# A change to a kernel

A Trainium2 kernel in Tile. Each change is traced through the code before it is run; then its result is given, and at the end why.

## The inputs

From the reference program:

~~~python
D_MODEL = 1024
BATCH = 1
SEQ = 1024
DEPTH = 1
N_META = 16
CONV_CH = 512
CONV_KERNEL = 31
RWKV_WIDTH = 512
RWKV_HEAD = 64
RWKV_HEADS = RWKV_WIDTH // RWKV_HEAD
RANK_W = 64
RANK_A = 64
RANK_G = 128
N_BRANCH = 2
SHIFT_TOTAL = 3 * RWKV_WIDTH + RANK_W + RANK_A + RANK_G
IN_SPLITS = [CONV_CH, 2 * CONV_CH, 2 * CONV_CH + SHIFT_TOTAL]
IN_TOTAL = 2 * CONV_CH + SHIFT_TOTAL + N_BRANCH * D_MODEL
RWKV_SPLITS = [RWKV_WIDTH, 2 * RWKV_WIDTH, 3 * RWKV_WIDTH, 3 * RWKV_WIDTH + RANK_W, 3 * RWKV_WIDTH + RANK_W + RANK_A]
PEER_HEADS = 8
PEER_NKEYS = 128
PEER_EXPERTS = PEER_NKEYS * PEER_NKEYS
PEER_DHALF = 128
PEER_TOPK = 16
TOK_BLOCK = 256
RMS_EPS = 1e-6
LN_EPS = 1e-5
GN_EPS = 64e-5
kernel_name = "hybrid_conformer_rwkv7_peer_block"
_drawn_inputs = setup_inputs
def setup_inputs(seed: int = 0) -> dict:
    key = jax.random.key(seed)
    ks = jax.random.split(key, 32)
    f32 = jnp.float32
    L = DEPTH
    D = D_MODEL
    def nrm(k, shape, s):
        return jax.random.normal(k, shape, f32) * s
    return {
        "x": nrm(ks[0], (BATCH, SEQ, D), 1.0),
        "meta_tokens": nrm(ks[1], (N_META, D), 1.0),
        "g_mix": 1.0 + nrm(ks[2], (L, D), 0.01),
        "w_in": nrm(ks[3], (L, D, IN_TOTAL), D ** -0.5),
        "conv_w": nrm(ks[4], (L, CONV_KERNEL, CONV_CH), CONV_KERNEL ** -0.5),
        "conv_b": nrm(ks[5], (L, CONV_CH), 0.01),
        "conv_ln_g": 1.0 + nrm(ks[6], (L, CONV_CH), 0.01),
        "conv_ln_b": nrm(ks[7], (L, CONV_CH), 0.01),
        "w_conv_out": nrm(ks[8], (L, CONV_CH, D), CONV_CH ** -0.5),
        "mu_shift": jax.random.uniform(ks[9], (L, SHIFT_TOTAL), f32),
        "w0": jax.random.uniform(ks[10], (L, RWKV_WIDTH), f32, -6.0, -1.0),
        "w_up": nrm(ks[11], (L, RANK_W, RWKV_WIDTH), 0.1 * RANK_W ** -0.5),
        "a0": nrm(ks[12], (L, RWKV_WIDTH), 0.1),
        "a_up": nrm(ks[13], (L, RANK_A, RWKV_WIDTH), 0.1 * RANK_A ** -0.5),
        "g_up": nrm(ks[14], (L, RANK_G, RWKV_WIDTH), RANK_G ** -0.5),
        "k_k": 0.85 + nrm(ks[15], (L, RWKV_WIDTH), 0.02),
        "k_a": 1.0 + nrm(ks[16], (L, RWKV_WIDTH), 0.02),
        "r_k": nrm(ks[17], (L, RWKV_HEADS, RWKV_HEAD), 0.1),
        "gn_g": 1.0 + nrm(ks[18], (L, RWKV_WIDTH), 0.01),
        "gn_b": nrm(ks[19], (L, RWKV_WIDTH), 0.01),
        "w_rwkv_out": nrm(ks[20], (L, RWKV_WIDTH, D), RWKV_WIDTH ** -0.5),
        "w_o": nrm(ks[21], (L, D, D), D ** -0.5),
        "g_ffn": 1.0 + nrm(ks[22], (L, D), 0.01),
        "w_q": nrm(ks[23], (L, D, PEER_HEADS * 2 * PEER_DHALF), D ** -0.5),
        "sub_keys": nrm(ks[24], (L, PEER_HEADS, 2, PEER_NKEYS, PEER_DHALF), PEER_DHALF ** -0.5),
        "expert_u": nrm(ks[25], (L, PEER_EXPERTS, D), D ** -0.5),
        "expert_v": nrm(ks[26], (L, PEER_EXPERTS, D), PEER_HEADS ** -0.5),
        "g_final": 1.0 + nrm(ks[27], (D,), 0.01),
    }
def setup_inputs(seed=0):
    import zlib
    import numpy as np
    out = dict(_drawn_inputs(seed))
    spreads = {}
    factors = {'g_mix': 3.775,
     'conv_b': 31.4,
     'conv_ln_g': 40.208,
     'conv_ln_b': 41.376,
     'w_up': 23.048,
     'a0': 2.683,
     'k_k': 32.952,
     'k_a': 3.892,
     'gn_g': 47.568,
     'gn_b': 46.296,
     'g_ffn': 26.328,
     'g_final': 38.767}
    for name, (base, spread) in spreads.items():
        noise = np.random.default_rng([zlib.crc32(name.encode()), seed]).standard_normal(out[name].shape)
        drawn = base * np.exp(spread * noise) if base else spread * noise
        out[name] = __import__('jax').numpy.asarray(drawn.astype(out[name].dtype))
    for name, factor in factors.items():
        out[name] = (out[name] * factor).astype(out[name].dtype)
    return out
~~~

## The kernel

This version passes the check below. Parts that the changes do not touch are left out, as marked.

~~~python
import math
from contextlib import ExitStack
import numpy as np
import concourse.bass as bass
import concourse.tile as tile
from concourse import mybir
F32 = mybir.dt.float32
F32R = mybir.dt.float32r
I32 = mybir.dt.int32
U32 = mybir.dt.uint32
AF = mybir.ActivationFunctionType
OP = mybir.AluOpType
AX = mybir.AxisListType
PSUM = bass.MemoryType.PSUM
DRAM = bass.MemoryType.DRAM
P = 128
D = 1024
NM = 16
S = 1024
T = NM + S
NCD = D // P
NCONV = 31
PADC = NCONV - 1 - NM
L = 64
DEC = math.exp(-0.5)
LEVELS = [16, 32]
GT = 32
NGT = 3
NDT = 8 - NGT
XD = 512 - P * NGT
WD = 512 + XD
DT = list(range(4, 8)) + list(range(NGT, 4))
NG, NQ, GB, NB = WD // GT, 512 // GT, 4, 4
NPRE = 16
LATER = -200000
V_GMIX, V_CB, V_LNG, V_LNB, V_MU = 0, 8, 12, 16, 20
V_W0, V_A0, V_KK, V_KA, V_RK = 34, 38, 42, 46, 50
V_GNG, V_GNB, V_GFFN, V_CW = 54, 58, 62, 70
NV = V_CW + 4 * NCONV
CAND = [(i, j) for i in range(16) for j in range(16) if (i + 1) * (j + 1) <= 16]
NCAND = len(CAND)
C_ID, C_BO, C_BOM, C_O512, C_IOTA = 0, 128, 256, 384, 512
NCP = 640
C_M3, C_LV, C_M16, C_S16, C_I16, C_SCAN = 640, 1024, 1280, 1408, 1536, 1792
WMAX = NM + 512
NC = C_SCAN + WMAX
def consts():
    c = np.zeros((P, NC), np.float32)
    i = np.arange(P)
    r, s = i[:, None], i[None, :]
    c[:, C_ID:C_ID + P] = r == s
    same = r // L == s // L
    st, inc = (r < s) & same, (r <= s) & same
    c[:, C_M3:C_M3 + 384] = np.concatenate([inc, st, inc], 1)
    def lvl(b):
        return (r // (2 * b) == s // (2 * b)) & ((r // b) % 2 == 1) & ((s // b) % 2 == 0)
    c[:, C_M16:C_M16 + P] = r // 16 == s // 16
    c[:, C_S16:C_S16 + P] = (r // 16 == s // 16) & (r < s)
# ... lines 59 to 67 left out
    m[NM::L] = 0
    c[:, C_SCAN:] = m[None]
    return c
def prepare(i):
    f = lambda n: np.asarray(i[n], np.float32)
    col = lambda a: a.reshape(-1, P).T
    def tiled(w):
        k, n = w.shape
        return np.ascontiguousarray(w.reshape(k // P, P, n // P, P).transpose(2, 1, 0, 3))
    vecs = np.concatenate(
        [col(f(n).reshape(-1)) for n in
         ("g_mix", "conv_b", "conv_ln_g", "conv_ln_b", "mu_shift", "w0", "a0", "k_k", "k_a",
          "r_k", "gn_g", "gn_b", "g_ffn")]
        + [f("conv_w")[0].T.reshape(4, P, NCONV).transpose(1, 0, 2).reshape(P, 4 * NCONV)], 1)
    return {
        "x": f("x")[0],
        "meta": f("meta_tokens"),
# ... lines 85 to 98 left out
def body(tc, a, out, dbg=None):
    nc = tc.nc
    V, A, G, PE, SY = nc.vector, nc.scalar, nc.gpsimd, nc.tensor, nc.sync
    dbg = dbg or {}
    def pool(es, name, bufs=1, space=None, side=None):
        kw = {}
        if space is not None:
            kw["space"] = space
        if side is not None:
            kw["side"] = side
        return es.enter_context(tc.tile_pool(name=name, bufs=bufs, reuse_waits="tile", **kw))
    top = ExitStack()
    cp = pool(top, "cp")
    dr = pool(top, "dr", space=DRAM)
    wps, nraw = ExitStack(), [2]
    wp = [pool(wps, "wp0", 2, side="right")]
    zps = pool(top, "zps", 2, PSUM)
    vec = cp.tile([P, NV], F32, name="vec")
    cst = cp.tile([P, NCP], F32, name="cst")
    hb = []
    def load_x(tile_, t0):
        for t in range(4):
            SY.dma_start(tile_[:, t], a["x"][(t0 + t) * P:(t0 + t + 1) * P])
    def residual(hf):
        hp = pool(top, f"hb{hf}", side="right" if hf else None)
        h = hp.tile([P, 4, D], F32, name=f"hbuf{hf}")
        load_x(h, 4 * hf)
        hb.extend(h[:, t] for t in range(4))
        idx.append(hp.tile([P, 4, P], I32, name=f"idx{hf}"))
        gate.append(hp.tile([P, 4, P], F32, name=f"gate{hf}"))
        if hf == 0:
            coef.append(hp.tile([P, P], F32, name="coef"))
    idx, gate, coef = [], [], []
    hist = cp.tile([P, 4, NCONV - 1], F32, name="hist")
    carry = cp.tile([P, 4, P], F32, name="carry")
    si = [0] * 4
    ident = cst[:, C_ID:C_ID + P]
    iota = cst[:, C_IOTA:C_IOTA + P]
    vc = lambda o, k=0: vec[:, o + k:o + k + 1]
    G.memset(carry, 0.0)
    zr = [dr.tile([P, 1 + T], F32, name=f"zr{j}") for j in range(14)]
    xg = [dr.tile([P, D], F32, name=f"xg{j}") for j in range(4)]
    gd = dr.tile([NG, P, P, GT], F32, name="gd")
    sga = [[dr.tile([P, 512], F32, name=f"sga{j}_{h}") for h in range(2)] for j in range(16)]
    sil = [[dr.tile([P, 512], F32, name=f"sil{j}_{h}") for h in range(2)] for j in range(4)]
    ogd = [[dr.tile([P, 512], F32, name=f"ogd{j}_{h}") for h in range(2)] for j in range(4)]
    def rstd(sp, ss, n, scale, eps, name):
        m = sp.tile([P, n], F32, name=f"{name}m", tag="rs_m")
        V.tensor_scalar(m, ss, scale, eps, op0=OP.mult, op1=OP.add)
        q = sp.tile([P, n], F32, name=f"{name}q", tag="rs_q")
        A.activation(q, m, AF.Sqrt)
        r = sp.tile([P, n], F32, name=f"{name}r", tag="rs_r")
        V.reciprocal(r, q)
        V.tensor_mul(q, r, r)
        V.scalar_tensor_tensor(q, q, -0.5, m, op0=OP.mult, op1=OP.mult)
        V.scalar_tensor_tensor(r, q, 1.5, r, op0=OP.add, op1=OP.mult)
        return r
    def rsqrt(y, m, t):
        A.activation(y, m, AF.Ln)
        A.activation(y, y, AF.Exp, scale=-0.5)
        A.activation(t, y, AF.Square)
        V.scalar_tensor_tensor(t, t, -0.5, m, op0=OP.mult, op1=OP.mult)
        V.scalar_tensor_tensor(y, t, 1.5, y, op0=OP.add, op1=OP.mult)
    def split(hi, lo, src, eng=G):
        A.activation(hi, src, AF.Copy)
        eng.tensor_sub(lo, src, hi.bitcast(F32))
    def mm3(ps, whi, wlo, xhi, xlo, first, last):
        PE.matmul(ps, whi, xhi, start=first, stop=False)
        PE.matmul(ps, whi, xlo, start=False, stop=False)
        PE.matmul(ps, wlo, xhi, start=False, stop=last)
    def wtile(src, name):
        raw = wp[0].tile([P, NCD, P], F32, name=name + "r", tag="wraw", bufs=nraw[0])
        SY.dma_start(raw, src)
        hi = wp[0].tile([P, NCD, P], F32R, name=name + "h", tag="whi")
        lo = wp[0].tile([P, NCD, P], F32R, name=name + "l", tag="wlo")
        split(hi, lo, raw)
        return raw, hi, lo
    def project(hf, es, between):
        off = NM if hf == 0 else 0
        W = off + 512
        side = "right" if hf else None
        hn = pool(es, f"hn{hf}", side=side)
        hhi = hn.tile([P, NCD, W], F32R, name="hhi")
        hlo = hn.tile([P, NCD, W], F32R, name="hlo")
        hmf = hn.tile([P, NCD, NM], F32, name="hmf") if off else None
        with ExitStack() as e2:
            xp = pool(e2, f"xp{hf}", side=side)
            xs = xp.tile([P, 4, D], F32, name="xs")
            load_x(xs, 4 * hf)
# ... lines 188 to 190 left out
            ss = xp.tile([P, 5], F32, name="ss")
            V.memset(ss[:, 4:5], 1.0)
            if off:
                xm = xp.tile([NM, D], F32, name="xm")
                SY.dma_start(xm, a["meta"])
                sq = xp.tile([P, D], F32, name="sq", bufs=2)
                A.activation(sq[:NM], xm, AF.Square, accum_out=ss[:NM, 4:5])
            for i in range(4):
                sq = xp.tile([P, D], F32, name="sq", bufs=2)
# ... lines 200 to 205 left out
            for c in range(NCD):
                g = vc(V_GMIX, c)
                if off:
                    pt = zps.tile([P, 512], F32, name="zp")
                    PE.transpose(pt[:, :NM], xm[:, c * P:(c + 1) * P], ident[:NM, :NM])
                    V.tensor_scalar_mul(hmf[:, c], pt[:, :NM], g)
                pt = zps.tile([P, 512], F32, name="zp")
# ... lines 213 to 217 left out
        def zmain(hi, lo):
            ps = zps.tile([P, 512], F32, name="zp")
            for c in range(NCD):
                mm3(ps, hi[:, c], lo[:, c], hhi[:, c, off:], hlo[:, c, off:], c == 0, c == NCD - 1)
            return ps
        with ExitStack() as e2:
            cv = pool(e2, f"cv{hf}", side=side)
            def zmeta(raw):
                ps = zps.tile([P, 512], F32, name="zp")[:, :NM]
                for c in range(NCD):
                    PE.matmul(ps, raw[:, c], hmf[:, c], start=c == 0, stop=c == NCD - 1)
                return ps
            def rwkv_inputs():
                for j in [12, 13] + [x for h in range(4) for x in (4 + h, h, 8 + h)]:
                    raw, hi, lo = wtile(a["w_in"][8 + j], "wr")
                    z = cv.tile([P, 1 + WMAX], F32, name="z", bufs=2)
# ... lines 234 to 246 left out
            cy = cv.tile([P, 4, 512], F32, name="cy")
            H = NCONV - 1
            nu = 4 if hf else 1
            lps = pool(e2, f"lps{hf}", 1, PSUM) if hf else zps
            def gated(ct):
                u = cv.tile([P, H + 512], F32, name="u", bufs=nu)
                sg = cv.tile([P, WMAX], F32, name="sg", bufs=min(nu, 2))
# ... lines 254 to 268 left out
                if off:
                    G.tensor_copy(hist[:, ct], u[:, 512:])
                return u
            def taps(us):
                for j in range(NCONV):
                    for ct, u in us:
                        cw = vc(V_CW + ct * NCONV, j)
                        if j == 0:
                            V.tensor_scalar(cy[:, ct], u[:, 0:512], cw, vc(V_CB, ct), op0=OP.mult, op1=OP.add)
                        else:
                            V.scalar_tensor_tensor(cy[:, ct], u[:, j:j + 512], cw, cy[:, ct], op0=OP.mult, op1=OP.add)
            def gates(j0, j1):
                for j in range(j0, j1):
                    _, hi, lo = wtile(a["w_in"][22 + j], "wb")
                    sb = cv.tile([P, 512], F32, name="sb", bufs=min(nu, 2))
                    A.activation(sb, zmain(hi, lo), AF.Sigmoid)
                    A.dma_start(sga[j][hf], sb)
# ... lines 286 to 297 left out
            pm = lps.tile([P, 512], F32, name="zp")
            for ct in range(4):
                PE.matmul(pm, cst[:, C_O512:C_O512 + P], cy[:, ct], start=ct == 0, stop=ct == 3)
            for ct in range(4):
                V.tensor_sub(cy[:, ct], cy[:, ct], pm)
            pv = lps.tile([P, 512], F32, name="zp")
            for ct in range(4):
                q = cv.tile([P, 512], F32, name="lq", tag="z", bufs=2)
                A.activation(q, cy[:, ct], AF.Square)
                PE.matmul(pv, cst[:, C_O512:C_O512 + P], q, start=ct == 0, stop=ct == 3)
            vm = cv.tile([P, 512], F32, name="lq", tag="z", bufs=2)
            V.tensor_scalar_add(vm, pv, 1e-5)
            rv = cv.tile([P, 512], F32, name="lr", tag="sb", bufs=min(nu, 2))
            vt = cv.tile([P, 512], F32, name="lq", tag="z", bufs=2)
# ... lines 312 to 316 left out
    def rwkv(hf, es):
        off = NM if hf == 0 else 0
        W = off + 512
        rw = pool(es, f"rw{hf}")
        pk = pool(es, f"pk{hf}", 2)
        pps = pool(es, f"pps{hf}", 1, PSUM)
        bps = pool(es, f"bps{hf}", 2, PSUM)
        cps = pool(es, f"cps{hf}", 2 if off else 3, PSUM)
        tps = pool(es, f"tps{hf}", 1, PSUM) if off else zps
        rcs = rw.tile([P, NC - NCP], F32, name="rcs")
        SY.dma_start(rcs, a["cst"][:, NCP:])
        scan = rcs[:, C_SCAN - NCP + NM - off:C_SCAN - NCP + NM - off + W]
        nb, nt, nm = 3, 2, 4 if off else 6
        COLS = ([(0, NM)] if off else []) + [(off, 512)]
        def shifted(j, o):
            z = rw.tile([P, 1 + W], F32, name="zin", tag="zin", bufs=2)
            SY.dma_start(z, zr[j][:, 0:1 + W] if off else zr[j][:, WMAX:])
            d = rw.tile([P, W], F32, name="zd", tag="tmp", bufs=3)
            G.tensor_sub(d, z[:, :W], z[:, 1:])
            V.scalar_tensor_tensor(o, d, vc(V_MU, j), z[:, 1:], op0=OP.mult, op1=OP.add)
        omka = rw.tile([P, 4], F32, name="omka")
        V.tensor_scalar(omka, vec[:, V_KA:V_KA + 4], -1.0, 1.0, op0=OP.mult, op1=OP.add)
        sts_all = {}
        lwa = rw.tile([P, W], F32, name="lwa")
        shifted(12, lwa)
        A.activation(lwa[:64], lwa[:64], AF.Tanh)
        lg = rw.tile([P, W], F32, name="lg")
        shifted(13, lg)
        A.activation(lg, lg, AF.Sigmoid)
        def prepare_pair(hp):
            fs = slice(hp * P, (hp + 1) * P)
            lora = rw.tile([P, P], F32, name="lora", bufs=1)
            SY.dma_start(lora, a["lora"][:, fs])
            w_s = rw.tile([P, W], F32, name="w_s", bufs=nt)
            a_s = rw.tile([P, W], F32, name="a_s", bufs=nb)
            for t0, n in COLS:
                ps = pps.tile([P, 512], F32, name="pp")
                PE.matmul(ps[:, :n], lora[:64], lwa[:64, t0:t0 + n], start=True, stop=True)
                A.activation(w_s[:, t0:t0 + n], ps[:, :n], AF.Sigmoid, bias=vc(V_W0, hp))
                ps = pps.tile([P, 512], F32, name="pp")
                PE.matmul(ps[:, :n], lora[64:], lwa[64:, t0:t0 + n], start=True, stop=True)
                A.activation(a_s[:, t0:t0 + n], ps[:, :n], AF.Sigmoid, bias=vc(V_A0, hp))
            kr = rw.tile([P, 2, W], F32, name="kr", bufs=nb)
            kt = rw.tile([P, W], F32, name="kt", bufs=nb)
            kk, r, k = kr[:, 0], kr[:, 1], kt
            shifted(4 + hp, k)
            cs = rw.tile([P, W], F32, name="cs", bufs=nt)
# ... lines 364 to 366 left out
            q = rw.tile([P, W], F32, name="q", tag="tmp", bufs=3)
            A.activation(q, kk, AF.Square)
            gi = rw.tile([P, W], F32, name="gi", bufs=nt)
# ... lines 370 to 372 left out
            gl = rw.tile([P, 9], F32, name="gl", bufs=nb)
# ... lines 374 to 376 left out
            m = rw.tile([P, W], F32, name="m", tag="tmp", bufs=3)
            for t0, n in COLS:
                ps = pps.tile([P, 512], F32, name="pp")
                PE.matmul(ps[:, :n], cst[:, C_BO:C_BO + P], q[:, t0:t0 + n], start=True, stop=True)
                V.tensor_scalar_max(m[:, t0:t0 + n], ps[:, :n], 1e-24)
            rn = rw.tile([P, W], F32, name="rn", tag="tmp", bufs=3)
            rsqrt(rn, m, q)
            V.tensor_mul(kk, kk, rn)
            t2 = rw.tile([P, W], F32, name="t2", tag="tmp", bufs=3)
# ... lines 386 to 391 left out
            v = rw.tile([P, W], F32, name="v", bufs=2 if off else 3)
            shifted(8 + hp, v)
            t3 = rw.tile([P, W], F32, name="t3", tag="tmp", bufs=3)
# ... lines 395 to 397 left out
            rko = rw.tile([P, P], F32, name="rko", bufs=1)
            V.tensor_scalar_mul(rko, cst[:, C_BO:C_BO + P], vc(V_RK, hp))
            bon = rw.tile([P, 512], F32, name="bon", bufs=2)
            def bonus():
                ps = pps.tile([P, 512], F32, name="pp")
                PE.matmul(ps, rko, t3[:, off:], start=True, stop=True)
                V.tensor_mul(bon, ps, v[:, off:])
            return kr, a_s, kt, v, gl, bon, bonus
        def span(p):
            return (0, NM) if p == 0 else (off + P * ((p - 1) % 4), P)
        def products(kr, bt, comp, compm):
            m16 = rcs[:, C_S16 - NCP:C_S16 + P - NCP]
            for h in range(2):
                hs = slice(64 * h, 64 * h + 64)
                if off:
                    pa = pps.tile([P, 512], F32, name="pp")[:NM, :NM]
                    PE.matmul(pa, bt[hs, :NM], kr[hs, 0, :NM], start=True, stop=True)
                    V.tensor_mul(compm[:, h], pa, m16[:NM, :NM])
                pa = pps.tile([P, 4, P], F32, name="pp")
# ... lines 417 to 419 left out
                d = pk.tile([P, 4, P], F32, name="dg", bufs=1)
                V.tensor_mul(d, pa, m16[:, None].to_broadcast([P, 4, P]))
                V.tensor_reduce(comp[:, :, h], d.rearrange("p q (b j) -> p q j b", j=16), axis=AX.X, op=OP.add)
        def invert(hp, comp, compm):
            nb = 66 if off else 64
            uc = dr.tile([66, 256], F32, name=f"uc{hf}_{hp}")
            SY.dma_start(uc[:64].rearrange("(x b) (i j) -> (b i) x j", b=8, i=16), comp.rearrange("p q h j -> p (q h) j"))
            if off:
                SY.dma_start(uc[64:].rearrange("h (i j) -> i h j", i=16), compm[:NM])
            u = pk.tile([66, 16, 16], F32, name="iu", bufs=1)
            SY.dma_start(u[:nb].rearrange("p i j -> p (i j)"), uc[:nb])
            z = pk.tile([66, 2, 16, 16], F32, name="iz", bufs=1)
            tmp = z[:, 1].rearrange("p i j -> p (i j)")
            G.tensor_copy(z[:nb, 0].rearrange("p i j -> p (i j)"), rcs[:nb, C_I16 - NCP:C_I16 + 256 - NCP])
            for j in range(15, 0, -1):
                w = 16 - j
                t = tmp[:nb, :j * w].rearrange("p (i c) -> p i c", i=j)
                G.tensor_mul(t, u[:nb, :j, j:j + 1].to_broadcast([nb, j, w]), z[:nb, 0, j:j + 1, j:].to_broadcast([nb, j, w]))
                G.tensor_sub(z[:nb, 0, :j, j:], z[:nb, 0, :j, j:], t)
            G.tensor_copy(z[:nb, 1], z[:nb, 0].rearrange("p i j -> p j i"))
            zo = dr.tile([2, 66, 256], F32, name=f"zo{hf}_{hp}")
            SY.dma_start(zo[:, :nb].rearrange("z p x -> p z x"), z[:nb].rearrange("p z i j -> p z (i j)"))
            zc = pk.tile([P, 2, 8, 16], F32, name="zc", bufs=2)
            for k in range(2):
                SY.dma_start(zc[:, k], zo[k, :64].rearrange("(x b) (i j) -> (b i) x j", b=8, i=16))
            zm = None
            if off:
                zm = pk.tile([NM, 2, 2, 16], F32, name="zm")
                for k in range(2):
                    SY.dma_start(zm[:, k], zo[k, 64:].rearrange("h (i j) -> i h j", i=16))
            return zc, zm
        def block(ps_, kr, bt, kt, v, gl, zc, zm):
            N, n = len(ps_), span(ps_[0])[1]
            spans = [slice(span(p)[0], span(p)[0] + n) for p in ps_]
            msk = rcs[:n, C_M3 - NCP:C_M3 + 384 - NCP].rearrange("p (x t) -> p x t", x=3)[:, :, :n]
            tm, m = [], []
            for ts in spans:
                ps = bps.tile([P, 4, P], F32, name="bp")
                for x, src in enumerate((kr[:, 0, ts], bt[:, ts], kt[:, ts], v[:, ts])):
                    PE.transpose(ps[:n, x], src, ident)
                t_ = pk.tile([P, 4, P], F32, name="tm", bufs=nm)
                A.activation(t_[:n], ps[:n], AF.Copy)
                tm.append(t_)
            for ts in spans:
                m_ = pk.tile([P, 2, 3, n], F32, name="am", tag="am" if n == P else "am0", bufs=nm if n == P else 1)
                for h in range(2):
                    hs = slice(64 * h, 64 * h + 64)
                    pa = bps.tile([P, 4, P], F32, name="bp")
                    PE.matmul(pa[:n, 0, :n], bt[hs, ts], kr[hs, 1, ts], start=True, stop=True)
                    PE.matmul(pa[:n, 1:3, :n], kt[hs, ts], kr[hs, :, ts], start=True, stop=True)
                    V.tensor_mul(m_[:n, h], pa[:n, :3, :n], msk)
                m.append(m_)
            zt = pk.tile([P, 4 * N, n], F32, name="zt", tag="zt" if n == P else "zt0", bufs=2)
            if n < P:
                G.tensor_copy(zt[:n], zm.rearrange("p z h j -> p (z h) j"))
            else:
                q = 2 * ((ps_[0] - 1) % 4)
                m16 = rcs[:, C_M16 - NCP:C_M16 + P - NCP].rearrange("p (o b j) -> p o b j", o=1, j=16).to_broadcast([P, 2 * N, 8, 16])
                for k in range(2):
                    G.tensor_mul(zt[:, 2 * N * k:2 * N * k + 2 * N].rearrange("p h (b j) -> p h b j", j=16),
                                 zc[:, k, q:q + 2 * N, None, :].to_broadcast([P, 2 * N, 8, 16]), m16)
            if n == P:
                al = pk.tile([P, 2, N, 2, P], F32, name="al", bufs=1 if off else 2)
                lm = rcs[:, C_LV - NCP:C_LV + 256 - NCP].rearrange("p (o x t) -> p o x t", o=1, x=2).to_broadcast([P, N, 2, P])
                for h in range(2):
                    hs = slice(64 * h, 64 * h + 64)
                    pn = bps.tile([P, N, P], F32, name="bp")
                    for x, ts in enumerate(spans):
                        PE.matmul(pn[:, x], kr[hs, 0, ts], bt[hs, ts], start=True, stop=True)
                    V.tensor_mul(al[:, h], pn[:, :, None, :].to_broadcast([P, N, 2, P]), lm)
            px = cps.tile([P, N, P], F32, name="cp_")
            for x in range(N):
                for h in range(2):
                    hs = slice(64 * h, 64 * h + 64)
                    PE.matmul(px[:n, x, hs], m[x][:n, h, 1], tm[x][:n, 3, hs], start=True, stop=True)
            x0 = pk.tile([P, N, P], F32, name="x0")
            A.activation(x0[:n], px[:n], AF.Copy)
            for kx in range(2 if n == P else 0):
                py = cps.tile([P, 2 * N, P], F32, name="cp_")
# ... lines 499 to 501 left out
                y = pk.tile([P, 2 * N, P], F32, name="y", bufs=1 if off else 2)
                A.activation(y, py, AF.Copy)
                pz = cps.tile([P, 2 * N, P], F32, name="cp_")
# ... lines 505 to 507 left out
                if kx == 0:
                    pt = cps.tile([P, 2 * N, P], F32, name="cp_")
# ... lines 510 to 512 left out
            pw = cps.tile([P, N, P], F32, name="cp_")
            for x in range(N):
                for h in range(2):
                    hs = slice(64 * h, 64 * h + 64)
                    PE.matmul(pw[hs, x, :n], tm[x][:n, 0, hs], zt[:n, 2 * x + h], start=True, stop=True)
            nw = pk.tile([P, N, P], F32, name="nw")
            A.activation(nw[:, :, :n], pw[:, :, :n], AF.Copy, scale=-1.0)
            pw = cps.tile([P, N, P], F32, name="cp_")
            for x in range(N):
                for h in range(2):
                    hs = slice(64 * h, 64 * h + 64)
                    PE.matmul(pw[:n, x, hs], zt[:n, 2 * x + h], x0[:n, x, hs], start=True, stop=True)
            npp = pk.tile([P, N, P], F32, name="npp")
            A.activation(npp[:n], pw[:n], AF.Copy, scale=-1.0)
            return [(m[x], tm[x], nw[:, x], npp[:, x], kr, gl) for x in range(N)]
        def chain(hp, p, oT, m, tm, nw, npp, kr, gl):
            t0, n = span(p)
            u = pk.tile([P, P], F32, name="u")
            sts = []
            for c in range(max(1, n // L)):
                ln = min(L, n)
                rs = slice(L * c, L * c + ln)
                ci = 0 if p == 0 else 2 * ((p - 1) % 4) + c + 1
                g = gl[:, ci:ci + 1]
                st, sn = sts_all[hp][si[hp] % 3], sts_all[hp][(si[hp] + 1) % 3]
                si[hp] += 1
                pu = tps.tile([P, 512], F32, name="tp_" if off else "zp")[:, :P]
                PE.matmul(pu[rs], ident[:n, rs], npp[:n], start=True, stop=False)
                PE.matmul(pu[rs], nw[:, rs], st, start=False, stop=True)
                A.activation(u[rs], pu[rs], AF.Copy)
                pss = tps.tile([P, 512], F32, name="tp_" if off else "zp")[:, :P]
                PE.matmul(pss, ident, st, start=True, stop=False)
                PE.matmul(pss, tm[rs, 2], tm[rs, 3], start=False, stop=False)
                PE.matmul(pss, tm[rs, 1], u[rs], start=False, stop=True)
                sts.append(st)
                for h in range(2):
                    hs = slice(64 * h, 64 * h + 64)
                    A.activation(sn[hs, hs], pss[hs, hs], AF.Copy, scale=g[hs])
            if p == 0:
                return
            po = tps.tile([P, 512], F32, name="tp_" if off else "zp")[:, :P]
            for h in range(2):
                hs = slice(64 * h, 64 * h + 64)
                PE.matmul(po[hs], tm[:, 3, hs], m[:, h, 2], start=True, stop=False)
                PE.matmul(po[hs], u[:, hs], m[:, h, 0], start=False, stop=False)
            for c in range(2):
                rs = slice(L * c, L * c + L)
                PE.matmul(po[:, rs], sts[c], kr[:, 1, t0 + L * c:t0 + L * c + L], start=False, stop=c == 1)
            A.activation(oT[:, t0 - off:t0 - off + P], po, AF.Copy)
        def finish(hp, oT, bon):
            fs = slice(hp * P, (hp + 1) * P)
            pm = bps.tile([P, 512], F32, name="bp")
            PE.matmul(pm, cst[:, C_BOM:C_BOM + P], oT, start=True, stop=True)
            o = rw.tile([P, W], F32, name="o", tag="tmp", bufs=3)[:, :512]
            V.tensor_sub(o, oT, pm)
            q2 = rw.tile([P, W], F32, name="q2", tag="tmp", bufs=3)[:, :512]
            A.activation(q2, o, AF.Square)
            pv = bps.tile([P, 512], F32, name="bp")
            PE.matmul(pv, cst[:, C_BOM:C_BOM + P], q2, start=True, stop=True)
            m = rw.tile([P, W], F32, name="m", tag="tmp", bufs=3)[:, :512]
            V.tensor_scalar_add(m, pv, 64e-5)
            rv = oT
            rsqrt(rv, m, q2)
            V.tensor_mul(o, o, rv)
            A.activation(o, o, AF.Identity, scale=vc(V_GNG, hp), bias=vc(V_GNB, hp))
            G.tensor_add(o, o, bon)
            gup = rw.tile([P, P], F32, name="gup")
            SY.dma_start(gup, a["g_up"][:, fs])
            pg = bps.tile([P, 512], F32, name="bp")
            PE.matmul(pg, gup, lg[:, off:], start=True, stop=True)
            V.tensor_mul(o, o, pg)
            SY.dma_start(ogd[hp][hf], o)
            if "og" in dbg:
                SY.dma_start(dbg["og"][hp][:, 512 * hf:512 * hf + 512], o)
        packs = ([0] if off else []) + [4 * hf + 1 + q for q in range(4)]
        def start(hp):
            kr, bt, kt, v, gl, bon, bonus = prepare_pair(hp)
            comp = pk.tile([P, 4, 2, 16], F32, name="comp", bufs=2)
            compm = pk.tile([NM, 2, 16], F32, name="compm", bufs=1) if off else None
            products(kr, bt, comp, compm)
            inv = invert(hp, comp, compm)
            bonus()
            return (kr, bt, kt, v, gl), bon, inv
        ready, oTs, bons = {}, {}, {}
        def close(held):
            hp, p, b_ = held
            chain(hp, p, oTs[hp], *b_)
            if p == packs[-1]:
                if off:
                    G.tensor_copy(carry[:, hp], sts_all[hp][si[hp] % 3])
                finish(hp, oTs[hp], bons[hp])
        def begin(hp):
            ins, bons[hp], inv = start(hp)
            ready[hp] = ins + inv
            sts_all[hp] = [rw.tile([P, P], F32, name=f"st{hp}_{k}", tag="st", bufs=6) for k in range(3)]
            si[hp] = 0
            G.tensor_copy(sts_all[hp][0], carry[:, hp])
            for k in (1, 2):
                G.memset(sts_all[hp][k], 0.0)
            oTs[hp] = rw.tile([P, 512], F32, name="oT", bufs=2)
        runs = ([[0]] if off else []) + [[4 * hf + 1, 4 * hf + 2], [4 * hf + 3, 4 * hf + 4]]
        begin(0)
        held = []
        for hp in range(4):
            for ps_ in runs:
                if ps_ is runs[0] and hp < 3:
                    begin(hp + 1)
                new = [(hp, p, b_) for p, b_ in zip(ps_, block(ps_, *ready[hp]))]
                for x in held:
                    close(x)
                held = new
        for x in held:
            close(x)
    def top16(v, i, s):
        V.max(v[:, 0:8], s)
        V.max_index(i[:, 0:8], v[:, 0:8], s)
        V.match_replace(s, v[:, 0:8], s, -3.0e38)
        V.max(v[:, 8:16], s)
        V.max_index(i[:, 8:16], v[:, 8:16], s)
    def route(tp, hf, hq, tv, ti):
        tf = tp.tile([P, 4, 4, 16], F32, name="tf")
        V.tensor_copy(tf, ti)
        V.tensor_scalar_mul(tf[:, :, 0::2], tf[:, :, 0::2], 128.0)
        cand = tp.tile([P, 4, 2, NCAND], F32, name="cand")
        e50 = tp.tile([P, 4, 2, NCAND], F32, name="e50")
# ... lines 638 to 645 left out
        bv_ = tp.tile([P, 4, 2, 16], F32, name="bv")
        bi = tp.tile([P, 4, 2, 16], U32, name="bi")
# ... lines 648 to 650 left out
        bf = tp.tile([P, 4, 2, 16], F32, name="bf")
        V.tensor_copy(bf, bi)
        ef = tp.tile([P, 4, 2, 16], F32, name="ef")
        for t in range(4):
            for h in range(2):
                oh = tp.tile([P, 16, NCAND], F32, name="oh", bufs=2)
                V.tensor_tensor(oh, bf[:, t, h, :, None].to_broadcast([P, 16, NCAND]),
                                iota[:, None, :NCAND].to_broadcast([P, 16, NCAND]), op=OP.is_equal)
                G.tensor_mul(oh, oh, e50[:, t, h:h + 1].to_broadcast([P, 16, NCAND]))
                V.tensor_reduce(ef[:, t, h], oh, axis=AX.X, op=OP.add)
# ... lines 661 to 664 left out
        sm = tp.tile([P, 4, 2], F32, name="sm")
        V.tensor_reduce(sm, bf, axis=AX.X, op=OP.add)
        V.reciprocal(sm, sm)
        V.tensor_mul(gate[hf][:, :, sl].rearrange("p t (h k) -> p t h k", h=2), bf, sm[:, :, :, None].to_broadcast([P, 4, 2, 16]))
    def mix_and_route(hf, es, xt):
        side = "right" if hf else None
        tp = pool(es, f"tp{hf}", 1, side=side)
        sp = pool(es, f"sp{hf}", 1, side=side)
        if xt is None:
            xt = pool(es, f"xt{hf}")
        mp = pool(es, f"mp{hf}", side=side)
        acc_ = pool(es, f"ac{hf}", 4, PSUM)
        sps = pool(es, f"sps{hf}", 2, PSUM)
        def loaded(src, name, tag):
            t = mp.tile([P, 2, 4, 512], F32R, name=name, tag=tag)
            for c in range(4):
                o = sp.tile([P, 512], F32, name="ld", bufs=3)
                SY.dma_start(o, src[c][hf])
                split(t[:, 0, c], t[:, 1, c], o)
            return t
        s2 = loaded(sil, "s2", "s2")
        o2 = loaded(ogd, "o2", "o2")
        m2 = xt.tile([P, 2, 8, 512], F32R, name="m2", tag="xt")
        for m in range(8):
            _, hi, lo = wtile(a["w_cr"][m], "wc")
            pa = acc_.tile([P, 512], F32, name="acc")
            for c in range(4):
                mm3(pa, hi[:, c], lo[:, c], s2[:, 0, c], s2[:, 1, c], c == 0, c == 3)
            ga = sp.tile([P, 512], F32, name="ga", tag="ld", bufs=3)
            SY.dma_start(ga, sga[m][hf])
            V.tensor_mul(ga, pa, ga)
            pb = acc_.tile([P, 512], F32, name="acc")
            for c in range(4):
                mm3(pb, hi[:, 4 + c], lo[:, 4 + c], o2[:, 0, c], o2[:, 1, c], c == 0, c == 3)
            gb = sp.tile([P, 512], F32, name="gb", tag="ld", bufs=3)
# ... lines 700 to 705 left out
        for n in range(2):
            ns = slice(512 * n, 512 * n + 512)
            acc = [acc_.tile([P, 512], F32, name="acc") for _ in range(4)]
# ... lines 709 to 717 left out
        gfb = mp.tile([P, D], F32, name="gfb", tag="o2")
        SY.dma_start(gfb, a["g_ffn"].to_broadcast([P, D]))
        ss = sp.tile([P, 4], F32, name="ss2")
        xn = mp.tile([P, 4, D], F32, name="xn", tag="s2")
# ... lines 722 to 728 left out
        x2 = xt.tile([P, 2, 8, 512], F32R, name="x2", tag="xt")
        for c in range(NCD):
            pt = acc_.tile([P, 512], F32, name="acc")
# ... lines 732 to 735 left out
        subk = mp.tile([P, 16, P], F32, name="subk", tag="o2") if hf else sp.tile([P, 16, P], F32, name="subk")
        SY.dma_start(subk, a["subk"])
        for m in range(16):
            _, hi, lo = wtile(a["w_q"][m], "wq")
            ps = acc_.tile([P, 512], F32, name="acc")
            for c in range(NCD):
                mm3(ps, hi[:, c], lo[:, c], x2[:, 0, c], x2[:, 1, c], c == 0, c == NCD - 1)
            q = sp.tile([P, 512], F32, name="qT", tag="ld", bufs=3)
            A.activation(q, ps, AF.Copy)
            p2 = sps.tile([P, 4, P], F32, name="sc")
            for t in range(4):
                PE.matmul(p2[:, t], q[:, t * P:(t + 1) * P], subk[:, m], start=True, stop=True)
            sc = sp.tile([P, 4, P], F32, name="sc_s", bufs=3 if hf else 6)
            A.activation(sc, p2, AF.Copy)
            if m % 4 == 0:
                tv = tp.tile([P, 4, 4, 16], F32, name="tv", bufs=2)
                ti = tp.tile([P, 4, 4, 16], U32, name="ti", bufs=2)
# ... lines 753 to 756 left out
        if "e" in dbg:
            for t in range(4):
                SY.dma_start(dbg["e"][4 * hf + t], idx[hf][:, t])
                SY.dma_start(dbg["gate"][4 * hf + t], gate[hf][:, t])
                SY.dma_start(dbg["h2"][4 * hf + t], hb[4 * hf + t])
        return x2
    def gather_rows(gp, tiles, nrow):
        GR = 1
        for tt in tiles:
            xn = gp.tile([P, D], F32, name="xng")
            SY.dma_start(xn, xg[tt])
            act = gp.tile([P, P], F32, name="act", bufs=2)
            y = hb[tt]
            held = []
            def add(js, rows_):
                for j, row in zip(js, rows_):
                    V.scalar_tensor_tensor(y, row[:, 1], act[:, j:j + 1], y, op0=OP.mult, op1=OP.add)
            for j0 in range(0, P, GR):
                js, rows_ = range(j0, j0 + GR), []
                for j in js:
                    row = gp.tile([P, 2, D], F32, name="row", bufs=nrow)
                    G.indirect_dma_start(out=row.rearrange("p a d -> p (a d)"), out_offset=None, in_=a["euv"],
                                         in_offset=bass.IndirectOffsetOnAxis(ap=idx[0][:, tt, j:j + 1], axis=0))
                    V.scalar_tensor_tensor(row[:, 0], row[:, 0], 1.0, xn, op0=OP.mult, op1=OP.mult, accum_out=act[:, j:j + 1])
                    rows_.append(row)
                sl = slice(j0, j0 + GR)
                A.activation(act[:, sl], act[:, sl], AF.Gelu)
                if held:
                    add(*held.pop())
                V.tensor_mul(act[:, sl], act[:, sl], gate[0][:, tt, sl])
                held.append((js, rows_))
                yield
            add(*held.pop())
    def gather_coefs(gp, tt, nrow):
        xn = gp.tile([P, D], F32, name="xng")
        SY.dma_start(xn, xg[tt])
        act = gp.tile([P, P], F32, name="act", bufs=2)
        twice = gp.tile([P, P], I32, name="twice")
        V.tensor_single_scalar(twice, idx[0][:, tt], 1, op=OP.logical_shift_left)
        for j in range(P):
            row = gp.tile([P, 2, D], F32, name="row", bufs=nrow)
            G.indirect_dma_start(out=row[:, 0], out_offset=None, in_=a["euv"].rearrange("e (k d) -> (e k) d", k=2),
                                 in_offset=bass.IndirectOffsetOnAxis(ap=twice[:, j:j + 1], axis=0))
            V.scalar_tensor_tensor(row[:, 0], row[:, 0], 1.0, xn, op0=OP.mult, op1=OP.mult, accum_out=act[:, j:j + 1])
# ... lines 801 to 803 left out
    def final(sp, tt, nrow):
        y = hb[tt]
        ss = sp.tile([P, 1], F32, name="ssf")
        q = sp.tile([P, D], F32, name="sqf", tag="xng")
        A.activation(q, y, AF.Square, accum_out=ss)
        r = rstd(sp, ss, 1, 1.0 / D, 1e-6, "rf")
        gq = sp.tile([P, 2, D], F32, name="gq", tag="row", bufs=nrow)
        SY.dma_start(gq[:, 0], a["g_fin"].to_broadcast([P, D]))
        V.scalar_tensor_tensor(q, y, r, gq[:, 0], op0=OP.mult, op1=OP.mult)
        SY.dma_start(out[tt * P:(tt + 1) * P], q)
    def spread_gates(es):
        sb = pool(es, "sg_", 2, side="right")
        ps_ = pool(es, "sgp", 2, PSUM)
        for s_, tt in enumerate(DT):
            hf, tl = divmod(tt, 4)
            src = []
            for k in range(3):
                f = sb.tile([P, P], F32, name="gsrc", tag="gsrc")
                if k < 2:
                    ii = sb.tile([P, P], I32, name="gint", tag="gint")
# ... lines 824 to 828 left out
                pt = ps_.tile([P, P], F32, name="gtp")
                PE.transpose(pt, f, ident)
                ft = sb.tile([P, P], F32, name=f"gT{k}")
                A.activation(ft, pt, AF.Copy)
                src.append(ft)
            neg = []
            for k in (0, 2):
                nt = sb.tile([P, P], F32, name=f"ng{k}")
                V.tensor_scalar_mul(nt, src[k], -1.0)
                neg.append(nt)
            for g in range(P // GT):
                gt = sb.tile([P, P, GT], F32, name="gt")
                for q in range(GT // 4):
                    pg = ps_.tile([P, 4, P], F32, name="pg", bufs=3)
                    t0 = GT * g + 4 * q
                    o2 = sb.tile([P, 4, P], F32, name="o2h", bufs=3)
                    V.tensor_tensor(o2, src[1][:, t0:t0 + 4, None].to_broadcast([P, 4, P]),
                                    iota[:, None, :].to_broadcast([P, 4, P]), op=OP.is_equal)
                    o1 = sb.tile([P, 4, P], F32, name="o1h", bufs=3)
                    for x in range(4):
                        t = t0 + x
                        if x == 3 and hf:
                            A.activation(o1[:, x], iota, AF.Abs, bias=neg[0][:, t:t + 1])
                            A.activation(o1[:, x], o1[:, x], AF.Relu, scale=neg[1][:, t:t + 1], bias=src[2][:, t:t + 1])
                        else:
                            (G if x >= 2 else V).tensor_scalar(o1[:, x], iota, src[0][:, t:t + 1], src[2][:, t:t + 1],
                                                               op0=OP.is_equal, op1=OP.mult)
                        PE.matmul(pg[:, x], o2[:, x], o1[:, x], start=True, stop=True)
                    A.activation(gt[:, :, 4 * q:4 * q + 4].rearrange("p i t -> p t i"), pg, AF.Copy)
                SY.dma_start(gd[P // GT * s_ + g], gt)
    def u_stage(b, g1, x2):
        _, hi, lo = wtile(a["eut"][b], "u")
        pu = zps.tile([P, 512], F32, name="zp")
        for c in range(NCD):
            mm3(pu, hi[:, c], lo[:, c], x2[:, 0, c], x2[:, 1, c], c == 0, c == NCD - 1)
        A.activation(g1, pu, AF.Gelu)
    def dense(es, x2, early, more):
        vb = pool(es, "vb", 2, side="right")
        cb = pool(es, "cb", side="right")
        yps = pool(es, "yps", 6, PSUM)
        gtile, rows = None, iter(())
        for g0 in range(0, P, NB):
            if g0 == len(early):
# ... lines 872 to 874 left out
            for b in blks:
                if b % GB == 0:
                    gtile = cb.tile([P, NG, GB, GT], F32, name="gblk", bufs=2)
# ... lines 878 to 881 left out
                else:
                    g1 = cb.tile([P, 512], F32, name="g1", bufs=2)
                    u_stage(b, g1, x2)
                V.tensor_mul(g1.rearrange("p (q t) -> p q t", q=NQ), g1.rearrange("p (q t) -> p q t", q=NQ), gtile[:, :NQ, b % GB])
                c2 = cb.tile([P, 2, WD], F32R, name="c2", bufs=NB + 1)
                split(c2[:, 0, :512], c2[:, 1, :512], g1)
                split(c2[:, 0, 512:].rearrange("p (q t) -> p q t", t=GT), c2[:, 1, 512:].rearrange("p (q t) -> p q t", t=GT),
                      gtile[:, NQ:, b % GB])
                cs.append(c2)
                for _ in range(3):
                    next(rows, None)
            for n in range(2):
                ns = slice(512 * n, 512 * n + 512)
                ys = [yps.tile([P, 512], F32, name="py") for _ in DT]
                for b, c2 in zip(blks, cs):
                    raw = vb.tile([P, 512], F32, name="vraw", bufs=3)
                    SY.dma_start(raw, a["euv"][b * P:(b + 1) * P, D + 512 * n:D + 512 * n + 512])
                    hi = vb.tile([P, 512], F32R, name="vhi")
                    lo = vb.tile([P, 512], F32R, name="vlo")
# ... lines 901 to 905 left out
                    V.tensor_add(hb[tt][:, ns], hb[tt][:, ns], ys[t])
        for _ in rows:
            pass
    with ExitStack() as e0:
        def beside():
            with ExitStack() as e1:
                rwkv(0, e1)
        project(0, e0, beside)
    residual(0)
    with ExitStack() as e0:
        mix_and_route(0, e0, None)
    eg = ExitStack()
    gp = pool(eg, "gp", 1)
    with ExitStack() as e0:
        project(1, e0, None)
    wps.close()
    with ExitStack() as e0:
        rwkv(1, e0)
    nraw[0] = 3
    wp[0] = pool(top, "wp1", 2, side="right")
    residual(1)
    xt1 = pool(top, "xt1", side="right")
    with ExitStack() as e0:
        x2 = mix_and_route(1, e0, xt1)
    with tc.high_priority(offset=LATER):
        for _ in gather_coefs(gp, NGT, 4):
            pass
        for _ in gather_rows(gp, [0], 4):
            pass
    with ExitStack() as e0:
        spread_gates(e0)
    eg.close()
    ep = ExitStack()
    pre = pool(ep, "pre")
    early = []
    for b in range(NPRE):
        early.append(pre.tile([P, 512], F32, name=f"pre{b}"))
        u_stage(b, early[b], x2)
    g2 = []
    def more():
        ep.close()
        g2.append(pool(top, "gp2"))
        return gather_rows(g2[0], range(1, NGT), 3)
    with ExitStack() as e0:
        dense(e0, x2, early, more)
    for tt in range(8):
        final(g2[0], tt, 3)
    top.close()
def kernel(**inputs):
    import concourse.bacc as _bacc
    from concourse.bass_utils import run_bass_kernel_spmd as _run
    arrays = prepare(inputs)
    nc = _bacc.Bacc("TRN2", target_bir_lowering=False, num_devices=1)
    aps = {n: nc.dram_tensor(n, v.shape, F32, kind="ExternalInput").ap() for n, v in arrays.items()}
    out = nc.dram_tensor("out", (S, D), F32, kind="ExternalOutput").ap()
    with tile.TileContext(nc, schedule_with_timeline_sim=True) as tc:
        body(tc, aps, out)
    r = _run(nc, [arrays], core_ids=[0])
    return r.results[0]["out"].reshape(1, S, D)
~~~

## The check

Each version is built for the chip and then run in the instruction-level simulator with its race detector on. The run must end, and the outputs must be finite and agree with the reference within bounds. A version can fail by a data race, a semaphore race, a deadlock, NaN or inf, wrong values, a read of memory that it has not written, or a refusal by the build. The simulator fills memory that was never written with NaN and refuses most reads of bytes that still belong to an earlier tile. Tile gives a tile its slot at its first write; tiles of one tag take their slots in the order in which the code first writes them, while other ready work may be reordered; a deadlock over slots is found when the kernel is built.

## Change 1, to the kernel above

~~~diff
--- before.py
+++ after.py
@@ -176,7 +176,7 @@
     def project(hf, es, between):
         off = NM if hf == 0 else 0
         W = off + 512
-        side = "right" if hf else None
+        side = "right"
         hn = pool(es, f"hn{hf}", side=side)
         hhi = hn.tile([P, NCD, W], F32R, name="hhi")
         hlo = hn.tile([P, NCD, W], F32R, name="hlo")
@@ -319,6 +319,7 @@
         W = off + 512
         rw = pool(es, f"rw{hf}")
         pk = pool(es, f"pk{hf}", 2)
+        wk = pk
         pps = pool(es, f"pps{hf}", 1, PSUM)
         bps = pool(es, f"bps{hf}", 2, PSUM)
         cps = pool(es, f"cps{hf}", 2 if off else 3, PSUM)
@@ -326,7 +327,7 @@
         rcs = rw.tile([P, NC - NCP], F32, name="rcs")
         SY.dma_start(rcs, a["cst"][:, NCP:])
         scan = rcs[:, C_SCAN - NCP + NM - off:C_SCAN - NCP + NM - off + W]
-        nb, nt, nm = 3, 2, 4 if off else 6
+        nb, nt, nm, nh = 3, 2, 4 if off else 6, 2
         COLS = ([(0, NM)] if off else []) + [(off, 512)]
         def shifted(j, o):
             z = rw.tile([P, 1 + W], F32, name="zin", tag="zin", bufs=2)
@@ -457,11 +458,11 @@
                 ps = bps.tile([P, 4, P], F32, name="bp")
                 for x, src in enumerate((kr[:, 0, ts], bt[:, ts], kt[:, ts], v[:, ts])):
                     PE.transpose(ps[:n, x], src, ident)
-                t_ = pk.tile([P, 4, P], F32, name="tm", bufs=nm)
+                t_ = wk.tile([P, 4, P], F32, name="tm", bufs=nm)
                 A.activation(t_[:n], ps[:n], AF.Copy)
                 tm.append(t_)
             for ts in spans:
-                m_ = pk.tile([P, 2, 3, n], F32, name="am", tag="am" if n == P else "am0", bufs=nm if n == P else 1)
+                m_ = wk.tile([P, 2, 3, n], F32, name="am", tag="am" if n == P else "am0", bufs=nm if n == P else 1)
                 for h in range(2):
                     hs = slice(64 * h, 64 * h + 64)
                     pa = bps.tile([P, 4, P], F32, name="bp")
@@ -515,14 +516,14 @@
                 for h in range(2):
                     hs = slice(64 * h, 64 * h + 64)
                     PE.matmul(pw[hs, x, :n], tm[x][:n, 0, hs], zt[:n, 2 * x + h], start=True, stop=True)
-            nw = pk.tile([P, N, P], F32, name="nw")
+            nw = wk.tile([P, N, P], F32, name="nw", bufs=nh)
             A.activation(nw[:, :, :n], pw[:, :, :n], AF.Copy, scale=-1.0)
             pw = cps.tile([P, N, P], F32, name="cp_")
             for x in range(N):
                 for h in range(2):
                     hs = slice(64 * h, 64 * h + 64)
                     PE.matmul(pw[:n, x, hs], zt[:n, 2 * x + h], x0[:n, x, hs], start=True, stop=True)
-            npp = pk.tile([P, N, P], F32, name="npp")
+            npp = wk.tile([P, N, P], F32, name="npp", bufs=nh)
             A.activation(npp[:n], pw[:n], AF.Copy, scale=-1.0)
             return [(m[x], tm[x], nw[:, x], npp[:, x], kr, gl) for x in range(N)]
         def chain(hp, p, oT, m, tm, nw, npp, kr, gl):
@@ -561,13 +562,13 @@
             A.activation(oT[:, t0 - off:t0 - off + P], po, AF.Copy)
         def finish(hp, oT, bon):
             fs = slice(hp * P, (hp + 1) * P)
-            pm = bps.tile([P, 512], F32, name="bp")
+            pm = pps.tile([P, 512], F32, name="pp")
             PE.matmul(pm, cst[:, C_BOM:C_BOM + P], oT, start=True, stop=True)
             o = rw.tile([P, W], F32, name="o", tag="tmp", bufs=3)[:, :512]
             V.tensor_sub(o, oT, pm)
             q2 = rw.tile([P, W], F32, name="q2", tag="tmp", bufs=3)[:, :512]
             A.activation(q2, o, AF.Square)
-            pv = bps.tile([P, 512], F32, name="bp")
+            pv = pps.tile([P, 512], F32, name="pp")
             PE.matmul(pv, cst[:, C_BOM:C_BOM + P], q2, start=True, stop=True)
             m = rw.tile([P, W], F32, name="m", tag="tmp", bufs=3)[:, :512]
             V.tensor_scalar_add(m, pv, 64e-5)
@@ -578,7 +579,7 @@
             G.tensor_add(o, o, bon)
             gup = rw.tile([P, P], F32, name="gup")
             SY.dma_start(gup, a["g_up"][:, fs])
-            pg = bps.tile([P, 512], F32, name="bp")
+            pg = pps.tile([P, 512], F32, name="pp")
             PE.matmul(pg, gup, lg[:, off:], start=True, stop=True)
             V.tensor_mul(o, o, pg)
             SY.dma_start(ogd[hp][hf], o)
@@ -613,16 +614,25 @@
         runs = ([[0]] if off else []) + [[4 * hf + 1, 4 * hf + 2], [4 * hf + 3, 4 * hf + 4]]
         begin(0)
         held = []
-        for hp in range(4):
-            for ps_ in runs:
-                if ps_ is runs[0] and hp < 3:
-                    begin(hp + 1)
-                new = [(hp, p, b_) for p, b_ in zip(ps_, block(ps_, *ready[hp]))]
-                for x in held:
-                    close(x)
-                held = new
-        for x in held:
-            close(x)
+        def pairs(hps):
+            for hp in hps:
+                for ps_ in runs:
+                    if ps_ is runs[0] and hp < 3:
+                        begin(hp + 1)
+                    new = [(hp, p, b_) for p, b_ in zip(ps_, block(ps_, *ready[hp]))]
+                    for x in held:
+                        close(x)
+                    held[:] = new
+        def rest(e2):
+            nonlocal wk, nm, nh
+            if off:
+                wk, nm, nh = pool(e2, "wk", 2, side="right"), 7, 4
+            pairs(range(nsplit, 4))
+            for x in held:
+                close(x)
+        nsplit = 1 if off else 0
+        pairs(range(nsplit))
+        return rest
     def top16(v, i, s):
         V.max(v[:, 0:8], s)
         V.max_index(i[:, 0:8], v[:, 0:8], s)
@@ -906,11 +916,12 @@
                     V.tensor_add(hb[tt][:, ns], hb[tt][:, ns], ys[t])
         for _ in rows:
             pass
-    with ExitStack() as e0:
-        def beside():
-            with ExitStack() as e1:
-                rwkv(0, e1)
-        project(0, e0, beside)
+    with ExitStack() as e1:
+        rest = []
+        with ExitStack() as e0:
+            project(0, e0, lambda: rest.append(rwkv(0, e1)))
+        with ExitStack() as e0:
+            rest[0](e0)
     residual(0)
     with ExitStack() as e0:
         mix_and_route(0, e0, None)
@@ -920,7 +931,7 @@
         project(1, e0, None)
     wps.close()
     with ExitStack() as e0:
-        rwkv(1, e0)
+        rwkv(1, e0)(e0)
     nraw[0] = 3
     wp[0] = pool(top, "wp1", 2, side="right")
     residual(1)
~~~

### Trace

**Step 1. The hunks, in order.**
- `project`: `side = "right"` moves pools hn0, xp0 and cv0 to the right-hand stack. hf=1 is unchanged.
- `rwkv`: new name `wk = pk` and new `nh = 2`.
- `block`: tags tm, am/am0, nw and npp come from `wk`; nw and npp get `bufs=nh`.
- `finish`: pm, pv and pg move from `bps` (tag bp, 2 banks) to `pps` (tag pp, 1 bank).
- Loop end: `pairs`, `rest`, `nsplit`. For hf=0, pair 0 runs inside `between` and pairs 1 to 3 run in `rest`, with a new right-hand pool wk, nm=7, nh=4.
- Bottom: e1 holds the rwkv(0) pools past project(0), and `rest[0](e0)` follows. The second half calls `rwkv(1, e0)(e0)`.

**Step 2. Names and closures.** `nonlocal wk, nm, nh` needs all three bound in `rwkv`; `wk = pk` and `nb, nt, nm, nh = ...` bind them. `held[:] = new` keeps the one list that `rest` reads. `nsplit` is bound before `rest` is called. `block` reads `wk` at call time, so pair 0 uses pk and later pairs use the new pool. The names close.

**Step 3. Pool nesting.** Is a pool closed out of stack order? Right side: wp0, hn0, cv0 open, and project's stack closes cv0 and hn0. Left side: rw0 and pk0 open under e1 and close after `rest`. The wk pool opens on the right above wp0 after hn0 is gone and closes with its own e0, before e1. The two sides are separate stacks. For PSUM, project(0) opens no pool, since `lps` is `zps` for hf=0. Banks: zps 2, pps 1, bps 2, cps 2, tps 1, which makes 8. This holds.

**Step 4. Space for wk.** tm is 7 x 2048 = 14336, am is 7 x 3072 = 21504, am0 is 384, nw is 4 x 1024 and npp is 4 x 1024. The sum is 44416 bytes per partition. It takes the place of hn0 (2 x 16896 + 512 = 34304) and cv0, which has at least cy 8192 and z 4232, so 46728 is freed. The place of the `between` call is left out, so whether cv0 was stacked with rwkv before is not visible; the printed sizes raise no refusal.

**Step 5. The order of pairs for hf=0.** `begin(0)` runs. hp=0, run [0]: `begin(1)`, block of p0, nothing held. Run [1,2]: block, then close p0. Run [3,4]: block, then close p1 and p2. `held` is then p3 and p4 of pair 0, and `rwkv` returns. In `rest`, hp=1, run [0]: `begin(2)` first, then block of p0, then close(p3) and close(p4), and the latter calls `finish(0)`. So the code writes `begin(2)` before `finish(0)`. This relative order equals the old one; only the pool used by finish differs.

**Step 6. The tm and am slots.** Pair 0's tiles stay in pk until p3 and p4 are closed: four tm in pk plus p0's released one, with `bufs=4`. The order is p0, p1, p2, p3, p4. p4 needs p0's slot, and p0 is closed in run [1,2], before run [3,4] is written. In wk, nm=7 holds three packs of two and one p0. No cycle comes from here.

**Step 7. finish in the single pp bank.** Question: can pm, pv and pg always get the one slot? The pp tiles, in code order around the place of step 5, are:
- `begin(2)`: the lora tiles, the `C_BO` tile for m, the `products` tiles, and finally bonus's `ps`;
- then `finish(0)`: pm, pv, pg.

In bonus: `ps = pps.tile(...)`, `PE.matmul(ps, rko, t3[:, off:], ...)`, `V.tensor_mul(bon, ps, v[:, off:])`. The bank that `ps` holds is released only after that tensor_mul.

The tensor_mul is the first write of bon for pair 2, so there it needs a slot of tag bon. That tag is `bon = rw.tile([P, 512], F32, name="bon", bufs=2)`. Its tiles in order are pair 0, pair 1, pair 2. Pair 2 takes pair 0's slot, which is released after the last reader of pair 0's bon.

That reader is `G.tensor_add(o, o, bon)` in `finish(0)`. Its `o` comes from `V.tensor_sub(o, oT, pm)` and `V.tensor_mul(o, o, rv)`, and rv comes from pv. So it needs pm and pv to have been written and read.

After the change, `pm = pps.tile([P, 512], F32, name="pp")` stands behind bonus(2)'s `ps` in the same tag with `bufs=1`.

The circle is therefore:
- pm waits for the pp slot held by bonus(2)'s ps;
- that ps waits for its reader, the tensor_mul into bon(2);
- the tensor_mul waits for bon(0)'s slot;
- bon(0) waits for the tensor_add in finish(0);
- the tensor_add waits for pm.

**Step 8. Can reordering break the circle?** The scheduler may move other ready work, but tiles of one tag are first written in code order. pm therefore cannot overtake bonus(2)'s ps in tag pp, and bon(2) cannot use bon(1)'s slot earlier, because `finish(1)` comes still later. The tensor_mul cannot start without its destination slot. Did the old code have the same circle? There pm, pv and pg took `bps`, tag bp, so finish(0) ran while ps sat in pp; then bon(0) was freed and bonus(2) completed. Only the moved lines close the circle.

**Step 9. The second half and earlier pairs.** Pairs 0 and 1 take the two fresh bon slots, so begin(0) and begin(1) pass. For hf=1, nsplit is 0 and `rest` runs all pairs: at hp=1, run 0, `begin(2)` again precedes the close that calls finish(0), and bon again has `bufs=2`. The same circle stands there. The st tag (`bufs=6`) needs only the chain of pair 0 to finish before pair 2's copies; the chains use tps, so that wait is satisfiable.

**Step 10. Left-out lines.** Lines 234-246 decide where `between` is called, and 386-397 are in `prepare_pair`. The printed lines of bonus, bon, pps and finish settle the circle without them.

**Step 11. Weighing.** Pools, names and the new wk space give no fault. The circle over pp and bon is certain under every schedule that keeps tag order, and a deadlock over slots is found when the kernel is built, before any simulation. The forecast is a deadlock at build, first met in the first half at begin(2) against finish(0).

Verdict before the run: it deadlocks (chance of passing: 4 in 100).

### Result

The version deadlocked.

~~~text
DeadlockException: Deadlock detected!
Tile gup_3402 (needed by I-3403, InstDMACopy from kernel.py::581) is waiting for a slot of tag 'gup' (without tag= or offset=, a tile's tag is its name) of pool 'rw0' (bufs=1); all of that tag's slots are held by gup_2869.
Tile wch_4288 (needed by I-4290, InstActivation from kernel.py::163) is waiting for a slot of tag 'whi' of pool 'wp0' (bufs=2); all of that tag's slots are held by wch_4206, wch_4247.
Tile wcr_4368 (needed by I-4369, InstDMACopy from kernel.py::171) is waiting for a slot of tag 'wraw' of pool 'wp0' (bufs=2); all of that tag's slots are held by wcr_4286, wcr_4327.
Tile zin_3200 (needed by I-3201, InstDMACopy from kernel.py::334) is waiting for a slot of tag 'zin' (without tag= or offset=, a tile's tag is its name) of pool 'rw0' (bufs=2); all of that tag's slots are held by zin_3156, zin_3194.
Tile bon_2678 (needed by I-2751, InstTensorTensor from kernel.py::405) is waiting for a slot of tag 'bon' (without tag= or offset=, a tile's tag is its name) of pool 'rw0' (bufs=2); all of that tag's slots are held by bon_1005, bon_1159.
Tile pp_2851 (needed by I-2852, InstMatmult from kernel.py::566) is waiting for a slot of tag 'pp' (without tag= or offset=, a tile's tag is its name) of pool 'pps0' (bufs=1); all of that tag's slots are held by pp_2749.
Tile tp__3643 (needed by I-3644, InstMatmult from kernel.py::541) is waiting for a slot of tag 'tp_' (without tag= or offset=, a tile's tag is its name) of pool 'tps0' (bufs=1); all of that tag's slots are held by tp__3634.
Tile oT_2758 (needed by I-3641, InstActivation from kernel.py::562) is waiting for a slot of tag 'oT' (without tag= or offset=, a tile's tag is its name) of pool 'rw0' (bufs=2); all of that tag's slots are held by oT_1085, oT_1239.
If the tiles on a line above must be live at the same time, raise bufs= for their tag or give some of them another tag.
  line 972, in kernel: with tile.TileContext(nc, schedule_with_timeline_sim=True) as tc:
~~~

## Trying a fix

Step 7 found this circle: `pp_2851`, needed by I-2852 at line 566, waits on `pp_2749`; `bon_2678`, needed by I-2751 at line 405, waits on `bon_1005` and `bon_1159`. Returning `pm`, `pv` and `pg` to `bps` cuts it in both halves without added SBUF.

~~~diff
--- before.py
+++ after.py
@@ -563,5 +563,5 @@
         def finish(hp, oT, bon):
             fs = slice(hp * P, (hp + 1) * P)
-            pm = pps.tile([P, 512], F32, name="pp")
+            pm = bps.tile([P, 512], F32, name="bp")
             PE.matmul(pm, cst[:, C_BOM:C_BOM + P], oT, start=True, stop=True)
             o = rw.tile([P, W], F32, name="o", tag="tmp", bufs=3)[:, :512]
@@ -569,5 +569,5 @@
             q2 = rw.tile([P, W], F32, name="q2", tag="tmp", bufs=3)[:, :512]
             A.activation(q2, o, AF.Square)
-            pv = pps.tile([P, 512], F32, name="pp")
+            pv = bps.tile([P, 512], F32, name="bp")
             PE.matmul(pv, cst[:, C_BOM:C_BOM + P], q2, start=True, stop=True)
             m = rw.tile([P, W], F32, name="m", tag="tmp", bufs=3)[:, :512]
@@ -580,5 +580,5 @@
             gup = rw.tile([P, P], F32, name="gup")
             SY.dma_start(gup, a["g_up"][:, fs])
-            pg = pps.tile([P, 512], F32, name="pp")
+            pg = bps.tile([P, 512], F32, name="bp")
             PE.matmul(pg, gup, lg[:, off:], start=True, stop=True)
             V.tensor_mul(o, o, pg)
~~~

For their slots, `pm`, `pv` and `pg` of `finish(0)` then stand behind earlier `bp` tiles of `block`, none of which needs `bonus` of pair 2. Its `tensor_add` frees the first `bon` slot, so the `pp` bank is freed too. PSUM stays at 8 banks and SBUF does not grow. The remaining risk is a fault hidden by the deadlock, in the new `wk` pool or in space shared with the right-hand project pools; the code order of the `bp` tiles matches the passing version. Chance of passing: 88 in 100.

The patched version passed the check.

The run confirms that the patched version builds and passes the simulator, though not on a chip. The patch cures the fault. It gives up one part of the change: `pm`, `pv` and `pg` leave `pps` for `bps`. The second half's share was not tested alone.

## Why change 1 failed

The deciding rule comes from the check's own text: tiles of one tag are first written in the order of the code, so a later taker of a one-slot tag cannot pass a holder that waits for it. Before the change, `finish` took its three tiles from tag bp of `bps`, and no earlier tile there waited for bonus(2). The message names the tiles; that `finish` frees pair 0's bon comes from the code.

On a chip. The build stops while the instructions are being ordered, so no program exists and nothing reaches a chip.

The trace in hindsight. The forecast was right and by the true cause. Step 7 decided it, and step 8 showed why no reordering helps and why the old tag bp was safe. The recount of step 4 agrees: 44416 bytes for wk, 46728 for the freed tiles listed. The first run met the circle in the first half: the waits name rw0 and pps0. Step 9's claim of the same circle in the second half was not run alone; the patched version passed with both halves on `bps`. Step 10 named left-out lines, and the verdict used none of them.

To carry over. When a change moves tiles into another tag, in PSUM or in SBUF, list that tag's first writes in code order across overlapping iterations. Check that a later taker does not find every slot of the tag held by tiles whose release waits, through another tag (here bon, `bufs=2`), for work that needs the later taker. With one slot, as here, a single such holder is enough.
